# A change to a kernel

A Trainium2 kernel in Tile for eight cores. Each change is traced through the code before it is run; then its result is given, and at the end why.

## The inputs

From the reference program:

~~~python
D_MODEL = 1024
BATCH = 1
SEQ = 256
DEPTH = 1
HEAD_DIM = 64
N_HEADS_NA = 8
N_HEADS_DIL = 8
D_NA = N_HEADS_NA * HEAD_DIM
D_DIL = N_HEADS_DIL * HEAD_DIM
D_MIX = D_NA + D_DIL
GRID_W = 64
NA_ROWS_MAX = 8
NA_COLS = 16
DIL_CONFIGS = ((128, 1), (512, 4), (2048, 16))
Q_BLOCK = 128
PEER_HEADS = 8
PEER_NKEYS = 128
PEER_N = PEER_NKEYS * PEER_NKEYS
PEER_DKEY = 256
PEER_TOPK = 16
PEER_TOKEN_BLOCK = 128
EPS = 1e-6
kernel_name = "hybrid_na_dilated_peer_block"
_drawn_inputs = setup_float32
def setup_float32(seed: int = 0) -> dict:
    key = jax.random.key(0)
    ks = jax.random.split(key, 16)
    f32 = jnp.float32
    L, D = DEPTH, D_MODEL
    def nrm(k, shape, std):
        return jax.random.normal(k, shape, f32) * std
    return {
        "x": nrm(ks[0], (BATCH, SEQ, D), 1.0),
        "c": nrm(ks[1], (BATCH, D), 1.0),
        "ada_w": nrm(ks[2], (L, D, 6 * D), 0.5 * D ** -0.5),
        "ada_b": nrm(ks[3], (L, 6 * D), 0.01),
        "norm1_g": 1.0 + nrm(ks[4], (L, D), 0.02),
        "w_in": nrm(ks[5], (L, D, 3 * D_MIX), D ** -0.5),
        "na_rpb": nrm(ks[6], (L, N_HEADS_NA, 2 * NA_ROWS_MAX - 1, 2 * NA_COLS - 1), 0.1),
        "out_norm_na_g": 1.0 + nrm(ks[7], (L, D_NA), 0.02),
        "out_norm_dil_g": 1.0 + nrm(ks[8], (L, D_DIL), 0.02),
        "w_out": nrm(ks[9], (L, D_MIX, D), D_MIX ** -0.5),
        "norm2_g": 1.0 + nrm(ks[10], (L, D), 0.02),
        "peer_wq": nrm(ks[11], (L, D, PEER_HEADS * PEER_DKEY), D ** -0.5),
        "peer_subkeys": nrm(ks[12], (L, 2, PEER_NKEYS, PEER_DKEY // 2), (PEER_DKEY // 2) ** -0.5),
        "peer_u": nrm(ks[13], (L, PEER_N, D), D ** -0.5),
        "peer_v": nrm(ks[14], (L, PEER_N, D), 1.0),
        "final_g": 1.0 + nrm(ks[15], (D,), 0.02),
    }
def setup_float32(seed=0):
    import zlib
    import numpy as np
    out = dict(_drawn_inputs(seed))
    spreads = {}
    factors = {'norm1_g': 4.169,
     'na_rpb': 2.865,
     'out_norm_na_g': 69.623,
     'out_norm_dil_g': 71.765,
     'final_g': 23.04,
     'norm2_g': 17.964}
    for name, (base, spread) in spreads.items():
        noise = np.random.default_rng([zlib.crc32(name.encode()), seed]).standard_normal(out[name].shape)
        drawn = base * np.exp(spread * noise) if base else spread * noise
        out[name] = __import__('jax').numpy.asarray(drawn.astype(out[name].dtype))
    for name, factor in factors.items():
        out[name] = (out[name] * factor).astype(out[name].dtype)
    return out
def setup_inputs():
    return {k: jnp.asarray(v).astype(jnp.bfloat16) for k, v in setup_float32(0).items()}
~~~

## The kernel

This version passes the check below. Parts that the changes do not touch are left out, as marked.

~~~python
from contextlib import ExitStack
import numpy as np
import ml_dtypes
import concourse.bass as bass
import concourse.tile as tile
from concourse import mybir
F32 = mybir.dt.float32
F16 = mybir.dt.float16
BF16 = mybir.dt.bfloat16
I32 = mybir.dt.int32
U16 = mybir.dt.uint16
AF = mybir.ActivationFunctionType
OP = mybir.AluOpType
AX = mybir.AxisListType
GROUPS = [list(range(8))]
# ... lines 16 to 29 left out
def _bias_table():
# ... lines 31 to 33 left out
    mult = (dist <= 64) * 1.0 + (dist % 4 == 0) + (dist % 16 == 0)
    logm = np.where(mult > 0, np.log(np.maximum(mult, 1e-9)), NEG)
# ... lines 36 to 43 left out
    me = np.broadcast_to(np.eye(8).astype(bf).view(np.uint16)[:, None, :], (8, 128, 8))
    return np.ascontiguousarray(np.concatenate([dil, na, me], axis=2)).reshape(1024, 584)
def kernel(tc, ins, outs):
    nc = tc.nc
    tbias = nc.inline_tensor(_bias_table(), name="tab_bias")
    out = outs[0]
    pid = nc.partition_id()
    v, s, g, pe, sy = nc.vector, nc.scalar, nc.gpsimd, nc.tensor, nc.sync
    ET = mybir.EngineType
    def after(inst, dep, why="bulk load behind an exchange"):
        tc.add_manual_dep(inst.ins, dep.ins.name,
                          mybir.DependencyInfo(mybir.DependencyClass.Sync, mybir.DependencyReason.DATA), reason=why)
        return inst
    with ExitStack() as st:
        cst = st.enter_context(tc.sbuf_pool(name="cst", bufs=1))
        big = st.enter_context(tc.sbuf_pool(name="big", bufs=1))
        wk = st.enter_context(tc.sbuf_pool(name="wk", bufs=1))
        rot = st.enter_context(tc.sbuf_pool(name="rot", bufs=2))
        upl = st.enter_context(tc.sbuf_pool(name="upl", bufs=5))
        pst = st.enter_context(tc.psum_pool(name="pst", bufs=2))
        psm = st.enter_context(tc.psum_pool(name="psm", bufs=2))
        psg = st.enter_context(tc.psum_pool(name="psg", bufs=2))
        st.enter_context(tc.manual_schedule(engines={ET.PE, ET.Activation, ET.DVE, ET.SP}))
        def exchange(dst, src, ready_behind, **pat):
            with tc.collective(replica_groups=GROUPS, shared_outs=[dst], sems=1) as cc:
                for signal in cc.barrier_signals:
                    tc.add_manual_dep(signal, ready_behind.ins.name, mybir.DependencyInfo(
                        mybir.DependencyClass.Sync, mybir.DependencyReason.DATA), reason="apart from the transposes")
                (recv,) = cc.sems
                inc = cc.remote_dma_broadcast_einops(dst, src, remote_sem=recv, **pat)
                cc.wait_inc(recv, inc, acquire=[dst])
        def exchanges(items):
            with tc.collective(replica_groups=GROUPS, shared_outs=[i[0] for i in items], sems=len(items)) as cc:
                incs = [cc.remote_dma_broadcast_einops(d, x, remote_sem=sem, **pat)
# ... lines 78 to 83 stand in the diff
        sy.dma_start(out=xa[:, 0, :], in_=ins["x"][0][0:128, :])
        s.dma_start(out=ct[:], in_=ins["c"].rearrange("o p -> p o"))
        s.preload_act_table_set("natural_log_exp_and_others")
        adaw = big.tile([128, 6144], BF16, name="adaw", tag="adaw")
        adsrc = ins["ada_w"][0]
        sy.dma_start(out=adaw[:, 0:2048], in_=adsrc[:, 0:2048])
        sy.dma_start(out=xa[:, 1, :], in_=ins["x"][0][128:256, :])
        vrow = cst.tile([56, 128], BF16, name="vrow")
        sy.dma_start(out=vrow[0:48, :], in_=ins["ada_b"].rearrange("o (k p) -> (o k) p", p=128))
        sy.dma_start(out=vrow[48:56, :], in_=ins["norm1_g"].rearrange("o (k p) -> (o k) p", p=128))
        win = big.tile([128, 8, 6, 64], BF16, name="win", tag="r3")
        wsrc = ins["w_in"].rearrange("o (k p) (c n) -> p (o k) c n", p=128, n=512)
        def load_win_b(a, b, k0, k1):
            return sy.dma_start(out=win[:, k0:k1, 2 * a + b, :], in_=wsrc[:, k0:k1, 3 * b + a, bass.ds(pid * 64, 64)])
        def load_win(a):
            for b in range(2):
                load_win_b(a, b, 0, 8)
        load_win_b(0, 0, 0, 8)
        load_win_b(0, 1, 0, 6)
        dif = cst.tile([128, 128], I32, name="dif")
        g.iota(dif[:], pattern=[[1, 128]], base=0, channel_multiplier=-1)
        sumi = cst.tile([128, 128], I32, name="sumi")
        g.iota(sumi[:], pattern=[[1, 128]], base=0, channel_multiplier=1)
        par = cst.tile([16, 128], I32, name="par")
        g.iota(par[:], pattern=[[0, 128]], base=0, channel_multiplier=1)
        zero = cst.tile([128, 256], BF16, name="zero")
        v.memset(zero[:], 0.0)
        def warm(n, pool=psg, tag="g"):
            wp = pool.tile([128, 256], F32, name="wp", tag=tag)
            for _ in range(n):
                pe.matmul(wp[:], lhsT=zero[:, 0:128], rhs=zero[:], start=True, stop=True)
        warm(6)
        identb = cst.tile([128, 128], BF16, name="identb")
        v.tensor_scalar(out=identb[:], in0=dif[:], scalar1=0, scalar2=None, op0=OP.is_equal)
        ident16 = cst.tile([128, 128], F16, name="ident16")
# ... lines 119 to 123 left out
        ident64 = cst.tile([128, 128], F16, name="ident64")
        v.tensor_scalar(out=ident64[:], in0=ident16[:], scalar1=DIL_SCALE, scalar2=None, op0=OP.mult)
# ... lines 126 to 133 left out
        code = cst.tile([128, 78], I32, name="code")
# ... lines 135 to 137 left out
        iotaA = cst.tile([128, 16, 16], F16, name="iotaA")
# ... lines 139 to 154 left out
        v.tensor_scalar(out=sg[:], in0=ct[:], scalar1=-1.0, scalar2=80.0, op0=OP.mult, op1=OP.min)
        def rpow(dst, ss):
            t = rot.tile(list(ss.shape), F32, name="lnt")
            s.activation(out=t[:], in_=ss, func=AF.Ln, bias=epst[0:ss.shape[0], :])
            s.activation(out=dst, in_=t[:], func=AF.Exp, scale=-0.5)
# ... lines 160 to 163 left out
        warm(6, pst, "t")
# ... lines 165 to 167 left out
        diag = wk.tile([128, 2, 128], F16, name="diag")
        def modulate(lo, n, act=False):
            ps = psm.tile([128, n], F32, name="mps", tag="m")
            for f in range(n):
                fc = 128 * (lo + f)
                last = pe.matmul(ps[:, f:f + 1], lhsT=adaw[:, fc:fc + 128], rhs=sc16[:], start=True, stop=True)
            mine = wk.tile([128, n], F32, name="mymod%d" % lo)
            s.activation(out=mine[:], in_=ps[:], func=AF.Copy) if act else v.tensor_copy(out=mine[:], in_=ps[:])
            got = last
            parts = wk.tile([128, 8, n], F32, name="mod8_%d" % lo)
            return got, parts, (parts[:], mine[:], dict(repeat="R p f -> S p R f"))
# ... lines 179 to 182 left out
        def mod_sum(dst, parts, lo, n):
            v.tensor_reduce(out=dst, in_=parts[:].rearrange("p r f -> p f r"), axis=AX.X, op=OP.add)
            return v.tensor_tensor(out=dst, in0=dst, in1=vec[:, lo:lo + n], op=OP.add)
        junk = big.tile([128, 2, 1024], BF16, name="junk", tag="wout")
        sc16 = cst.tile([128, 1], F16, name="sc16")
        def silu():
# ... lines 189 to 191 left out
            v.tensor_tensor(out=sc16[:], in0=sg[:], in1=ct[:], op=OP.mult)
        def squares(b):
            s.activation(out=junk[:, b, 0:512], in_=xa[:, b, 0:512], func=AF.Square, accum_out=ssx[:, b, 0:1])
            v.scalar_tensor_tensor(out=junk[:, b, 512:1024], in0=xa[:, b, 512:1024], scalar=1.0, in1=xa[:, b, 512:1024],
                                   op0=OP.mult, op1=OP.mult, accum_out=ssx[:, b, 1:2])
            if b == 0:
                silu()
            v.tensor_scalar(out=ss1[:, b:b + 1], in0=ssx[:, b, 1:2], scalar1=1.0 / 1024, scalar2=EPS, op0=OP.mult, op1=OP.add)
            s.activation(out=ss1[:, b:b + 1], in_=ssx[:, b, 0:1], func=AF.Ln, bias=ss1[:, b:b + 1], scale=1.0 / 1024)
            s.activation(out=r0[:, b:b + 1], in_=ss1[:, b:b + 1], func=AF.Exp, scale=-0.5)
        def diagonal(b):
            v.tensor_scalar(out=diag[:, b, :], in0=identb[:], scalar1=r0[:, b:b + 1], scalar2=None, op0=OP.mult)
        CK = range(8)
        xTp = [(psm if j % 2 == 0 else psg).tile([128, 2, 256], F32, name="xTp%d" % j, tag="s" if j % 2 == 0 else "g")
# ... lines 206 to 212 left out
        got_my, parts1, m_exchange = modulate(0, 16)
        exchanges([m_exchange])
        squares(1)
        vec = cst.tile([128, 72], F32, name="vec")
        vps = pst.tile([128, 56], BF16, name="vps", tag="t")
# ... lines 218 to 226 left out
        v.scalar_tensor_tensor(out=A1[:], in0=modA[:, 8:16], scalar=1.0, in1=vec[:, 48:56], op0=OP.add, op1=OP.mult)
# ... lines 228 to 231 left out
        after(load_win_b(0, 1, 6, 8), got_my)
        load_win(1)
        sy.dma_start(out=rpb[:], in_=bass.AP(rh.tensor, 4 * 31 - 48, [[1, 64], [31, 7], [1, 64]]))
        bias = big.tile([128, 584], U16, name="bias", tag="bias")
        sy.dma_start(out=bias[:], in_=tbias[bass.ds(pid * 128, 128), :])
        load_win(2)
        dilb = bias[:, 0:512].bitcast(F16).rearrange("p (b k) -> p b k", b=2)
# ... lines 239 to 244 left out
        hT = big.tile([128, 8, 256], F16, name="hT", tag="r2")
        for k in CK:
            i = xTp[k // 2][:, k % 2, :]
            if (k // 2) % 2 == 0:
                hT_inst = v.tensor_scalar(out=hT[:, k, :], in0=i, scalar1=A1[:, k:k + 1], scalar2=modA[:, k:k + 1],
                                          op0=OP.mult, op1=OP.add)
            else:
                s.activation(out=hT[:, k, :], in_=i, func=AF.Identity, scale=A1[:, k:k + 1], bias=modA[:, k:k + 1])
        iotaT = cst.tile([128, 128, 16], F16, name="iotaT")
        iota_inst = g.iota(iotaT[:], pattern=[[1, 128], [0, 16]], base=0, channel_multiplier=0,
               allow_small_or_imprecise_dtypes=True)
        tc.add_manual_dep(iota_inst.ins, hT_inst.ins.name,
                          mybir.DependencyInfo(mybir.DependencyClass.NoSync, mybir.DependencyReason.DATA),
                          reason="not ahead of the exchanges")
        sps = [[(psm if h == 0 else psg).tile([128, 256], F32, name="sp%d%d" % (h, b), tag="s" if h == 0 else "g")
                for b in range(2)] for h in range(2)]
        pps = [psm.tile([128, 256], F32, name="pp%d" % j, tag="m") for j in range(2)]
        qk = [wk.tile([128, 256], F16, name="qk%d" % j) for j in range(2)]
        vv = wk.tile([128, 2, 128], F16, name="vv")
        oT = wk.tile([128, 256], F16, name="oT")
# ... lines 265 to 268 left out
        v_evac = [pst.tile([128, 128], F32, name="ppv", tag="t") for _ in range(2)]
# ... lines 270 to 278 left out
        s.activation(out=qk[0][:], in_=pps[0][:], func=AF.Copy, scale=0.125)
# ... lines 280 to 283 left out
        for b in range(2):
            for half in range(2):
                lo = 3 - 2 * b - half
                pe.matmul(sps[0][b][64 * half:64 * half + 64, :], lhsT=flip[0:64, 0:64],
# ... lines 288 to 295 left out
        for h in (1, 0):
            for b in range(2):
                mx = wk.tile([128, 1], F32, name="mx%d%d" % (h, b))
                v.tensor_reduce(out=mx[:], in_=sps[h][b][:], axis=AX.X, op=OP.max, negate=True)
                p = wk.tile([128, 256], F16, name="p%d%d" % (h, b))
# ... lines 301 to 305 left out
        def scale_p(h, b):
            p = ps_[h, b]
            v.tensor_scalar(out=p[:], in0=p[:], scalar1=sms[h, b][:], scalar2=None, op0=OP.mult)
# ... lines 309 to 318 left out
        for b in range(2):
            s.activation(out=vv[:, b, :], in_=v_evac[b][:], func=AF.Copy)
        ptp1 = psm.tile([128, 2, 2, 128], F16, name="ptp1", tag="m")
        ptp0 = [(psm, psg)[b].tile([128, 2, 128], F16, name="ptp0%d" % b, tag="mg"[b]) for b in range(2)]
        mod2 = psg.tile([128, 24], F32, name="mps", tag="g")
# ... lines 324 to 327 left out
        pTs = [wk.tile([128, 2, 2, 128], F16, name="pT%d" % h) for h in range(2)]
        s.activation(out=pTs[1][:], in_=ptp1[:], func=AF.Copy)
# ... lines 330 to 332 left out
        s.activation(out=mine_b[:], in_=mod2[:], func=AF.Copy)
        parts2 = wk.tile([128, 8, 24], F32, name="mod8_16")
        m2_exchange = (parts2[:], mine_b[:], dict(repeat="R p f -> S p R f"))
# ... lines 336 to 342 left out
        v.tensor_scalar(out=oT[:], in0=ops[:], scalar1=ogf[:], scalar2=None, op0=OP.mult)
        vx = pst.tile([128, 272], BF16, name="vx", tag="t")
# ... lines 345 to 349 left out
        s.activation(out=vec[:, 56:72], in_=vx[:, 0:16], func=AF.Copy)
        xcT = wk.tile([128, 256], BF16, name="xcT")
        s.activation(out=xcT[:], in_=vx[:, 16:272], func=AF.Copy)
        warm(2, pst, "t")
# ... lines 354 to 357 left out
        oall = big.tile([128, 8, 256], F16, name="oall", tag="r0")
        ss16 = wk.tile([16, 256], BF16, name="ss16")
        exchanges([m2_exchange] + [(oall[64 * h:64 * h + 64], oT[64 * h:64 * h + 64, :],
                                    dict(repeat="R (a b) f -> S (R a) b f", sizes=dict(a=8))) for h in range(2)] + [
                   (ss16[:], ssb[:], dict(repeat="R p f -> S (R p) f"))])
        skT = cst.tile([128, 2, 128], BF16, name="skT")
        skp = psm.tile([128, 2, 128], BF16, name="skp", tag="s")
        for j in range(2):
            pe.transpose(skp[:, j, :], subk[:, j, :], identb[:])
        v.tensor_copy(out=skT[:].rearrange("p q (m j) -> p j q m", j=2), in_=skp[:].rearrange("p j (q m) -> p j q m", q=2))
        Uq = [upl.tile([128, 4, 1024], BF16, name="uq") for _ in range(2)]
        us = ins["peer_u"].rearrange("o (a b) d -> a (o b) d", a=128)
        vs = ins["peer_v"].rearrange("o (a b) d -> a (o b) d", a=128)
        bulk = []
        def load_rows(dst, src, il, dep=None, c0=0, c1=1024):
            d = sy.dma_start(out=dst[:, il % 4, c0:c1], in_=src[:, bass.ds(pid * 16 + il, 1), c0:c1])
            if dep is not None:
                after(d, dep)
            if len(bulk) >= 3 and c1 != 256:
                after(d, bulk[-3], "paced bulk load")
            bulk.append(d)
        wq = big.tile([128, 8, 256], BF16, name="wq", tag="wq")
        for il in range(6):
            load_rows(Uq[il // 4], us, il, got_o if il == 3 else None)
        sy.dma_start(out=wq[:], in_=ins["peer_wq"].rearrange("o (k p) n -> p (o k) n", p=128))
        UT = big.tile([128, 16, 8, 128], BF16, name="UT")
        gl = big.tile([128, 16, 256], F16, name="gl")
        done_t = [0]
        Vq = []
        def load_v():
            del bulk[:]
            Vq.extend(upl.tile([128, 4, 1024], BF16, name="uq") for _ in range(4))
            for c0, n in ((0, 512), (512, 256), (768, 256)):
                for il in range(0, 16, 1024 // n):
                    d = sy.dma_start(out=Vq[il // 4][:, il % 4:il % 4 + 1024 // n, c0:c0 + n],
# ... lines 393 to 399 stand in the diff
        uts = []
        def u_transposes_pe(il, halves=(0, 1)):
            done_t[0] = il + halves[-1]
            for hf in halves:
                pool, tag = (psg, "g") if wide[0] and il % 2 else (pst, "t")
                ut = pool.tile([128, 4, 128], BF16, name="ut", tag=tag)
                for c in range(4):
                    cc_ = 4 * hf + c
                    pe.transpose(ut[:, c, :], Uq[il // 4][:, il % 4, 128 * cc_:128 * cc_ + 128], identb[:])
                uts.append((il, hf, ut))
        def u_evac(ev):
            for e in ev:
                il, hf, ut = uts.pop(0)
                if e == "v":
                    v.tensor_copy(out=UT[:, il, 4 * hf:4 * hf + 4, :], in_=ut[:])
                else:
                    s.activation(out=UT[:, il, 4 * hf:4 * hf + 4, :], in_=ut[:], func=AF.Copy)
        def u_transposes(ev, upto):
            while done_t[0] < upto:
                u_transposes_pe(done_t[0])
                u_evac(ev)
        u_transposes("ss", 1)
        modB = cst.tile([128, 24], F32, name="modB")
        mod_sum(modB[:], parts2, 16, 24)
        G1, SH2, SC2 = modB[:, 0:8], modB[:, 8:16], modB[:, 16:24]
        mine2 = wk.tile([128, 2, 8], F32, name="mine2")
        A2 = mine2[:, 1, :]
        v.scalar_tensor_tensor(out=A2, in0=SC2, scalar=1.0, in1=vec[:, 56:64], op0=OP.add, op1=OP.mult)
        v.tensor_copy(out=mine2[:, 0, :], in_=G1)
        v.tensor_tensor(out=mine2[:], in0=mine2[:], in1=myhot.unsqueeze(1).broadcast_to([128, 2, 8]), op=OP.mult)
        own2 = cst.tile([128, 2], F32, name="own2")
        v.tensor_reduce(out=own2[:], in_=mine2[:], axis=AX.X, op=OP.add)
        h2n = wk.tile([128, 8, 264], F16, name="h2n")
        v.tensor_copy(out=h2n[:, :, 256], in_=SH2)
        u_transposes("vv", 2)
        dG = wk.tile([128, 128], F16, name="dG")
        v.tensor_scalar(out=dG[:], in0=ident16[:], scalar1=own2[:, 0:1], scalar2=None, op0=OP.mult)
# ... lines 437 to 441 left out
        for k in range(8):
            for h in range(2):
                sl = slice(64 * h, 64 * h + 64)
                pe.matmul(yps[h][:], lhsT=wcol[sl, k, :], rhs=oall[sl, k, :], start=(k == 0), stop=(k == 7))
# ... lines 446 to 452 left out
        tw = [wk.tile([128, 256], F16, name="tw%d" % h) for h in range(2)]
        for h in range(2):
            v.tensor_tensor(out=tw[h][:], in0=yps[h][:], in1=r1[h][:], op=OP.mult)
        pe.matmul(x2p[:], lhsT=identb[:], rhs=xcT[:], start=True, stop=False)
        u_transposes_pe(2)
        for h in range(2):
            pe.matmul(x2p[:], lhsT=dG[:], rhs=tw[h][:], start=False, stop=(h == 1))
        u_evac("sv")
        h2o = wk.tile([128, 256], F16, name="h2o")
        sq2 = wk.tile([128, 256], BF16, name="sq2")
        s.activation(out=h2o[:], in_=x2p[:], func=AF.Copy, scale=own2[:, 1:2])
        s.activation(out=sq2[:], in_=x2p[:], func=AF.Square)
        u_transposes_pe(3)
        u_transposes_pe(4)
        ss2p = psm.tile([1, 256], F32, name="ss2p", tag="m")
        pe.matmul(ss2p[:], lhsT=ones[:, 0:1], rhs=sq2[:], start=True, stop=True)
        u_evac("vv")
        v.tensor_copy(out=x2[:], in_=x2p[:])
        ss2b = wk.tile([1, 256], BF16, name="ss2b")
        got_h = v.tensor_copy(out=ss2b[:], in_=ss2p[:])
        u_evac("ss")
        u_transposes_pe(5)
        qbp = psm.tile([128, 2], F32, name="qbp", tag="s")
        for q in range(2):
            for c in range(8):
                pe.matmul(qbp[:, q:q + 1], lhsT=wq[:, c, 128 * q:128 * q + 128], rhs=h2n[:, c, 256:257],
                          start=(c == 0), stop=(c == 7))
        u_evac("vv")
        qb = cst.tile([128, 2], F32, name="qb")
        v.tensor_copy(out=qb[:], in_=qbp[:])
        warm(3, psm, "s")
        h2T = big.tile([128, 8, 256], F16, name="h2T", tag="r1")
        ss8 = wk.tile([8, 256], BF16, name="ss8")
        xnew = wk.tile([128, 8, 32], F32, name="xnew")
        exchanges([(h2T[:], h2o[:], dict(repeat="R p f -> S p R f")),
                   (ss8[:], ss2b[:], dict(repeat="R p f -> S (R p) f")),
                   (xnew[:], x2[:], dict(rearrange="R p (S t) -> S p R t"))])
        transposed = []
# ... lines 491 to 496 stand in the diff
            ap_ = psm.tile([128, 257], F32, name="ap", tag="m")
            for c in range(8):
                pe.matmul(ap_[:], lhsT=UT[:, il, c, :], rhs=h2n[:, c, 0:257], start=(c == 0), stop=(c == 7))
            ub = rot.tile([128, 1], F32, name="ub")
            s.activation(out=ub[:], in_=ap_[:, 256:257], func=AF.Copy)
            s.activation(out=gl[:, il, :], in_=ap_[:, 0:256], func=AF.Gelu, bias=ub[:])
        load_v()
        r2 = wk.tile([128, 256], F16, name="r2")
        r2p = psm.tile([128, 256], F32, name="r2p", tag="m")
        pe.matmul(r2p[:], lhsT=one8[:], rhs=ss8[:], start=True, stop=True)
        rpow(r2[:], r2p[:])
        s.preload_act_table_set("gelu_and_others")
        qT = wk.tile([128, 2, 256], F16, name="qT")
        qf = wk.tile([128, 2, 256], F32, name="qf", tag="w2b")
# ... lines 511 to 519 stand in the diff
            o = qT[:, q, :].rearrange("p (h r t) -> p r h t", h=2, r=8)
# ... lines 521 to 527 stand in the diff
                pe.matmul(scp[:, q, b, :], lhsT=qT[:, q, 128 * b:128 * b + 128], rhs=skT[:, q, :], start=True, stop=True)
        ge = wk.tile([128, 2, 16], F32, name="ge")
        def route():
            scs = wk.tile([128, 4, 128], I32, name="scs", tag="w2c")
            v.scalar_tensor_tensor(out=scs[:], in0=scp[:].rearrange("p q b n -> p (q b) n").bitcast(I32), scalar=-128,
                                   in1=iota7[:].unsqueeze(1).broadcast_to([128, 4, 128]),
                                   op0=OP.bitwise_and, op1=OP.bitwise_or)
            top = wk.tile([128, 2, 2, 16], F32, name="top")
            topf = top[:].rearrange("p q b a -> p (q b) a")
            x0 = scs[:].bitcast(F32)
            x1 = wk.tile([128, 4, 128], F32, name="x1", tag="w2a")
            for i in range(4):
                v.max(out=topf[:, i, 0:8], in_=x0[:, i, :])
            for i in range(4):
                v.match_replace(out=x1[:, i, :], in_to_replace=topf[:, i, 0:8], in_values=x0[:, i, :], imm_value=-3.0e38)
            for i in range(4):
                v.max(out=topf[:, i, 8:16], in_=x1[:, i, :])
            tix = wk.tile([128, 4, 16], I32, name="tix")
            v.tensor_scalar(out=tix[:], in0=topf.bitcast(I32), scalar1=127, scalar2=None, op0=OP.bitwise_and)
            tixb = wk.tile([128, 4, 16, 16], F16, name="tixb", tag="w2d")
            g.tensor_copy(out=tixb[:], in_=tix[:].unsqueeze(3).broadcast_to([128, 4, 16, 16]))
            cand = wk.tile([128, 2, 78], F32, name="cand")
            for (o, a0, na, nb) in ((0, 0, 2, 16), (32, 2, 2, 5), (42, 4, 12, 3)):
                v.tensor_tensor(out=cand[:, :, o:o + na * nb].rearrange("p b (x y) -> p b x y", y=nb),
                                in0=top[:, 0, :, a0:a0 + na].unsqueeze(3).broadcast_to([128, 2, na, nb]),
                                in1=top[:, 1, :, 0:nb].unsqueeze(2).broadcast_to([128, 2, na, nb]), op=OP.add)
            ci = cand[:].bitcast(I32)
            v.scalar_tensor_tensor(out=ci, in0=ci, scalar=-256, in1=code[:].unsqueeze(1).broadcast_to([128, 2, 78]),
                                   op0=OP.bitwise_and, op1=OP.bitwise_or)
            best = wk.tile([128, 2, 16], F32, name="best")
            c1 = wk.tile([128, 2, 78], F32, name="c1")
            for b in range(2):
                v.max(out=best[:, b, 0:8], in_=cand[:, b])
            for b in range(2):
# ... lines 562 to 569 left out
            v.tensor_scalar(out=pa[:, 1], in0=bi, scalar1=15, scalar2=None, op0=OP.bitwise_and)
            paf = wk.tile([128, 4, 16], F16, name="paf")
            v.tensor_copy(out=paf[:], in_=pa[:].rearrange("p q b j -> p (q b) j"))
            gd = wk.tile([128, 2, 16], F32, name="gd")
            return paf, gd, tixb
        identf = wk.tile([128, 128], F32, name="identf")
        def route2(paf, gd, tixb):
            v.tensor_scalar(out=gd[:], in0=ge[:], scalar1=-1.0, scalar2=1.0, op0=OP.mult, op1=OP.add)
            eq = wk.tile([128, 4, 16, 16], F16, name="eq", tag="w2b")
            v.tensor_tensor(out=eq[:], in0=paf[:].unsqueeze(2).broadcast_to([128, 4, 16, 16]),
                            in1=iotaA[:].unsqueeze(1).broadcast_to([128, 4, 16, 16]), op=OP.is_equal)
            late = v.reciprocal(out=gd[:], in_=gd[:])
            v.tensor_tensor(out=eq[:], in0=eq[:], in1=tixb[:], op=OP.mult)
            v.scalar_tensor_tensor(out=ge[:], in0=ge[:], scalar=1.0, in1=gd[:], op0=OP.add, op1=OP.mult)
            v.tensor_tensor(out=eq[:, :, 0:8], in0=eq[:, :, 0:8], in1=eq[:, :, 8:16], op=OP.add)
            gz = wk.tile([128, 2], F32, name="gz")
            v.tensor_reduce(out=gz[:], in_=ge[:], axis=AX.X, op=OP.add)
            v.tensor_tensor(out=eq[:, :, 0:4], in0=eq[:, :, 0:4], in1=eq[:, :, 4:8], op=OP.add)
            v.reciprocal(out=gz[:], in_=gz[:])
            v.tensor_tensor(out=eq[:, :, 0:2], in0=eq[:, :, 0:2], in1=eq[:, :, 2:4], op=OP.add)
            pk = wk.tile([128, 2, 3, 16], F16, name="pk")
            v.tensor_copy(out=identf[:], in_=identb[:])
            v.tensor_tensor(out=pk[:, :, 2, :], in0=ge[:], in1=gz[:].unsqueeze(2).broadcast_to([128, 2, 16]), op=OP.mult)
            v.tensor_tensor(out=pk[:, :, 0:2, :].rearrange("p b q j -> p q b j"),
                            in0=eq[:, :, 0].rearrange("p (q b) j -> p q b j", b=2),
                            in1=eq[:, :, 1].rearrange("p (q b) j -> p q b j", b=2), op=OP.add)
            return pk, late
        def send_route(pk, behind):
            pkp = psg.tile([48, 256], F16, name="pkp", tag="g")
            for b in range(2):
                pe.transpose(pkp[:, 128 * b:128 * b + 128], pk[:, b].rearrange("p a b -> p (a b)"), ident16[:])
            pks = wk.tile([48, 8, 2, 16], F16, name="pks")
            got_route = v.tensor_copy(out=pks[:], in_=pkp[:].rearrange("p (b s t) -> p s b t", b=2, s=8))
# ... lines 603 to 609 stand in the diff
        el = wk.tile([128, 16, 32], F16, name="el")
        lo = wk.tile([128, 32], F16, name="lo")
        hi = wk.tile([128, 32], F16, name="hi")
        def one_hots(b, rt):
            if b == 0:
                v.tensor_scalar(out=hi[:], in0=rt[:, 1, :], scalar1=16392.5, scalar2=None, op0=OP.add)
                v.scalar_tensor_tensor(out=lo[:], in0=rt[:, 1, :], scalar=16400.0, in1=hi[:], op0=OP.add, op1=OP.subtract)
            sl = slice(16 * b, 16 * b + 16)
            v.scalar_tensor_tensor(out=eh[:, :, sl], in0=iotaT[:, 0:128:16, :], scalar=16400.0,
                                   in1=hi[:, sl].unsqueeze(1).broadcast_to([128, 8, 16]), op0=OP.add, op1=OP.is_equal)
            v.tensor_tensor(out=el[:, :, sl], in0=lo[:, sl].unsqueeze(1).broadcast_to([128, 16, 16]),
# ... lines 621 to 695 stand in the diff
                self.name, self.t0, self.n = name, t0, n
                self.xg = wk.tile([128, 2, n, 4], BF16, name="xg" + name)
                self.sq = {} if name == "a" else wk.tile([128, 8, n, 4], BF16, name="sqf" + name)
                self.cs = psg.tile([4 * n, 1], F32, name="cs" + name, tag="g")
                self.where = (pool, tag)
            def multiply(self, a, b, c0, c1, ev, then={}):
                n, w = c1 - c0, b - a
                nm = "%s_%d_%d" % (self.name, a, c0)
                ypart = wk.tile([128, 8, n, w], BF16, name="ypart" + nm)
                for c in range(c0, c1):
                    yp = psm.tile([128, 8 * w], F32, name="yp", tag="ms"[c // 2 % 2])
                    for il in range(16):
                        pe.matmul(yp[:], lhsT=Vq[il // 4][:, il % 4, 128 * c:128 * c + 128],
                                  rhs=Wv[:, il, :, a // 16, a % 16:a % 16 + w], start=(il == 0), stop=(il == 15))
                    src = yp[:].rearrange("p (s t) -> p s t", t=w)
                    if ev[c - c0] == "s":
                        s.activation(out=ypart[:, :, c - c0, :], in_=src, func=AF.Copy, scale=G2[:, c:c + 1])
                    else:
                        v.tensor_scalar(out=ypart[:, :, c - c0, :], in0=src, scalar1=G2[:, c:c + 1], scalar2=None,
                                        op0=OP.mult)
                    if c in then:
                        then[c]()
                return send(ypart[:].rearrange("p s c t -> p (s c t)"), rearrange="R p (S f) -> S p R f")
            def residual(self, a, b, c0, c1):
                self.ysum = psm.tile([128, (b - a) * (c1 - c0)], F32, name="ysum", tag="m")
                pe.matmul(self.ysum[:], lhsT=identf[:], rhs=xnew[:, c0:c1, a:b], start=True, stop=False)
            def finish(self, a, b, c0, c1, yall, on_pe, between=None):
                n, w, sl, tl = c1 - c0, b - a, slice(c0, c1), slice(a - self.t0, b - self.t0)
                if on_pe:
                    for r in range(8):
                        pe.matmul(self.ysum[:], lhsT=identb[:], rhs=yall[:, r, :], start=False, stop=(r == 7))
                    x3 = self.ysum[:].rearrange("p (c t) -> p c t", t=w)
                else:
# ... lines 729 to 733 left out
                    v.tensor_tensor(out=x3, in0=x3, in1=xnew[:, sl, a:b], op=OP.add)
# ... lines 735 to 738 left out
                else:
                    s.activation(out=self.sq[:, sl, tl, :], in_=x3.unsqueeze(3).broadcast_to([128, n, w, 4]), func=AF.Square)
                gf = vec[:, 64 + c0:64 + c1].unsqueeze(2).broadcast_to([128, n, w])
                pair = lambda ap: ap.rearrange("p (k q) t -> p k q t", q=2)
                v.tensor_tensor(out=self.xg[:, :, tl, c0 // 2:c1 // 2].rearrange("p q t k -> p k q t"), in0=pair(x3),
                                in1=gf.rearrange("p (k q) t -> p k q t", q=2), op=OP.mult)
            def sums(self, c0, c1):
                for c in range(c0, c1):
                    pe.matmul(self.cs[:], lhsT=self.sq[:, c].rearrange("p t k -> p (t k)"),
                              rhs=ones[:, 0:1], start=(c == 0), stop=(c == 7))
            def fold(self, a, c0):
                sq = self.sq[a, c0]
                w = sq.shape[2]
                self.sq[a, c0] = wk.tile([128, w], F32, name="sqs%d_%d" % (a, c0))
                v.tensor_reduce(out=self.sq[a, c0][:], in_=sq[:].rearrange("p c t -> p t c"), axis=AX.X, op=OP.add)
            def folded(self):
                n = self.n
                self.both = both = wk.tile([128, n, 4], BF16, name="sqboth")
                spread = lambda t: t[:].unsqueeze(2).broadcast_to([128, t.shape[1], 4])
                v.tensor_tensor(out=both[:, 0:16], in0=spread(self.sq[0, 0]), in1=spread(self.sq[0, 4]), op=OP.add)
                v.tensor_copy(out=both[:, 16:n], in_=spread(self.sq[16, 0]))
            def folded_sums(self):
                pe.matmul(self.cs[:], lhsT=self.both[:].rearrange("p t k -> p (t k)"), rhs=ones[:, 0:1], start=True, stop=True)
            def flips(self):
                pool, tag = self.where
                self.fp = [pool.tile([4 * self.n, 128], BF16, name="fp%s%d" % (self.name, q), tag=tag) for q in range(2)]
                for q in range(2):
                    pe.transpose(self.fp[q][:], self.xg[:, q].rearrange("p t k -> p (t k)"), identb[:])
            def norm(self):
                self.r3 = wk.tile([4 * self.n, 1], F32, name="r3_" + self.name)
                rpow(self.r3[:], self.cs[:])
            def store(self):
                fo = wk.tile([4 * self.n, 256], BF16, name="fo" + self.name)
                v.tensor_scalar(out=fo[:, 0:128], in0=self.fp[0][:], scalar1=self.r3[:], scalar2=None, op0=OP.mult)
                s.activation(out=fo[:, 128:256], in_=self.fp[1][:], func=AF.Copy, scale=self.r3[:])
                self.fall = send(fo[:], repeat="R p f -> S p R f")
            def write(self, eng):
# ... lines 776 to 784 stand in the diff
                                             5: lambda: A.finish(0, 16, 4, 8, yb, False), 6: lambda: A.fold(0, 4)})
        yd = B.multiply(CUT, 32, 0, 6, "ssssss", {3: lambda: A.finish(16, CUT, 0, 8, yc, False),
                                                 4: lambda: (A.fold(16, 0), A.folded())})
        yf = B.multiply(CUT, 32, 6, 8, "sv")
        A.folded_sums()
        A.norm()
        A.flips()
        B.residual(CUT, 32, 6, 8)
        B.finish(CUT, 32, 0, 6, yd, False, A.store)
        B.finish(CUT, 32, 6, 8, yf, True)
        B.sums(0, 6)
        B.sums(6, 8)
# ... lines 797 to 802 stand in the diff
~~~

## The check

Each version is built for the chip and then run in the instruction-level simulator with its race detector on. The run must end, and the outputs must be finite and agree with the reference within bounds. A version can fail by a data race, a semaphore race, a deadlock, NaN or inf, wrong values, a read of memory that it has not written, or a refusal by the build. The simulator fills memory that was never written with NaN and refuses most reads of bytes that still belong to an earlier tile. Tile gives a tile its slot at its first write; tiles of one tag take their slots in the order in which the code first writes them, while other ready work may be reordered; a deadlock over slots is found when the kernel is built.

## Change 1, to the kernel above

~~~diff
--- before.py
+++ after.py
@@ -78,6 +78,15 @@
                         for (d, x, pat), sem in zip(items, cc.sems)]
                 for (d, x, pat), sem, inc in zip(items, cc.sems, incs):
                     cc.wait_inc(sem, inc, acquire=[d])
+        def open_sends(lands):
+            held = ExitStack()
+            cc = held.enter_context(tc.collective(replica_groups=GROUPS, shared_outs=lands, sems=len(lands)))
+            slots = list(cc.sems)
+            def send(dst, src, **pat):
+                sem = slots.pop(0)
+                inc = cc.remote_dma_broadcast_einops(dst, src, remote_sem=sem, **pat)
+                cc.wait_inc(sem, inc, acquire=[dst])
+            return held, slots, send
         ct = cst.tile([128, 1], BF16, name="ct")
         subk = cst.tile([128, 2, 128], BF16, name="subk")
         xa = big.tile([128, 2, 1024], BF16, name="xa", tag="r1")
@@ -393,7 +402,7 @@
                                      in_=vs[:, bass.ds(pid * 16 + il, 1024 // n), c0:c0 + n])
                     if len(bulk) == 1:
                         after(d, transposed[-1])
-                    elif len(bulk) in (6, 7, 8, 9):
+                    elif len(bulk) in (5, 6, 7, 12, 13, 14, 15):
                         after(d, bulk[-3], "paced bulk load")
                     bulk.append(d)
         wide = [True]
@@ -491,6 +500,8 @@
         for il, n in ((6, 2), (8, 4), (12, 4)):
             d = sy.dma_start_transpose(out=UT[:, il:il + n].rearrange("p i c e -> p (i c) e"),
                                        in_=us[:, bass.ds(pid * 16 + il, n), :].rearrange("a i d -> a (i d)"))
+            if il == 6:
+                after(d, got_h)
             transposed.append(d)
         sy.dma_start(out=adaw[:, 5120:6144], in_=adsrc[:, 5120:6144])
         def a_block(il):
@@ -511,9 +522,10 @@
         def normalise(eng, c0, c1):
             eng.tensor_tensor(out=h2n[:, c0:c1, 0:256], in0=h2T[:, c0:c1, :],
                               in1=r2[:].unsqueeze(1).broadcast_to([128, c1 - c0, 256]), op=OP.mult)
-        normalise(g, 5, 8)
+        normalise(g, 6, 8)
+        normalise(v, 0, 3)
+        normalise(v, 3, 6)
         for q in range(2):
-            normalise(v, q, q + 1)
             pp = psm.tile([128, 256], F32, name="pq", tag="s")
             for c in range(8):
                 pe.matmul(pp[:], lhsT=wq[:, c, 128 * q:128 * q + 128], rhs=h2T[:, c, :], start=(c == 0), stop=(c == 7))
@@ -521,7 +533,7 @@
             v.tensor_tensor(out=qf[:, q, :], in0=pp[:], in1=r2[:], op=OP.mult)
             v.tensor_scalar(out=o, in0=qf[:, q, :].rearrange("p (r h t) -> p r h t", h=2, t=16), scalar1=qb[:, q:q + 1],
                             scalar2=None, op0=OP.add)
-        normalise(v, 2, 5)
+        a_block(0)
         scp = psm.tile([128, 2, 2, 128], F32, name="scp", tag="s")
         for q in range(2):
             for b in range(2):
@@ -603,7 +615,7 @@
             rt = wk.tile([128, 3, 32], F16, name="rt")
             exchange(rt[:], pks[:].rearrange("p s b t -> p (s b t)"), behind,
                      rearrange="R (k j) (S t) -> S (R j) k t", sizes=dict(k=3))
-            after(bulk[3], got_route)
+            after(bulk[2], got_route)
             return rt
         ohs = big.tile([128, 2, 2, 128, 16], F16, name="ohs", tag="wout")
         eh = wk.tile([128, 8, 32], F16, name="eh")
@@ -621,75 +633,77 @@
                             in1=iotaA[:], op=OP.is_equal)
             v.tensor_tensor(out=eh[:, :, sl], in0=eh[:, :, sl],
                             in1=rt[:, 2, sl].unsqueeze(1).broadcast_to([128, 8, 16]), op=OP.mult)
-            for t0 in (0, 8):
+            one_hots_half(b, rt, 0)
+        def one_hots_half(b, rt, half):
+            for t0 in (8 * half,):
                 sl, ts = slice(16 * b + t0, 16 * b + t0 + 8), slice(t0, t0 + 8)
                 v.tensor_tensor(out=ohs[:, b, 0, :, ts], in0=rt[:, 0, sl].unsqueeze(1).broadcast_to([128, 128, 8]),
                                 in1=iotaT[:, :, ts], op=OP.is_equal)
                 v.tensor_tensor(out=ohs[:, b, 1, :, ts].rearrange("p (h l) t -> p h l t", l=16),
                                 in0=eh[:, :, sl].unsqueeze(2).broadcast_to([128, 8, 16, 8]),
                                 in1=el[:, :, sl].unsqueeze(1).broadcast_to([128, 8, 16, 8]), op=OP.mult)
-        gss = [big.tile([128, 128, 16], F16, name="gs%d" % b, tag="r%d" % b) for b in range(2)]
-        def gate_matrix(b, tqs, ev):
-            gs = gss[b]
-            for tq in tqs:
-                pool, tag = ((psg, "g"), (pst, "t"))[tq // 2]
+        gss = [big.tile([128, 2, 128, 8], F16, name="gs%d" % b, tag="r%d" % b) for b in range(2)]
+        grs = [big.tile([128, 2, 8, 16, 8], F16, name="gr%d" % b, tag="r%d" % (2 + b)) for b in range(2)]
+        def gate_matrix(b, half, send_gates):
+            gs, gr = gss[b][:, half], grs[b][:, half]
+            for q in range(2):
+                pool, tag = ((psg, "g"), (pst, "t"))[half]
                 gp = pool.tile([128, 4, 128], F32, name="gp", tag=tag)
                 for tl in range(4):
-                    t = 4 * tq + tl
+                    t = 8 * half + 4 * q + tl
                     pe.matmul(gp[:, tl, :], lhsT=ohs[:, b, 0, :, t], rhs=ohs[:, b, 1, :, t], start=True, stop=True)
-                o, i = gs[:, :, 4 * tq:4 * tq + 4], gp[:].rearrange("p t x -> p x t")
-                last = v.tensor_copy(out=o, in_=i) if ev[tq] == "v" else s.activation(out=o, in_=i, func=AF.Copy)
-            if 3 not in tqs:
-                return None
-            after(bulk[10 + 3 * b], last)
-            gr = big.tile([128, 8, 16, 16], F16, name="gr%d" % b, tag="r%d" % (2 + b))
-            exchanges([m3_exchange][b:] + [(gr[:].rearrange("p r i t -> p r (i t)"), gs[:].rearrange("p x t -> p (x t)"),
-                                            dict(rearrange="R p (S f) -> S p R f"))])
-            return gr
+                last = s.activation(out=gs[:, :, 4 * q:4 * q + 4], in_=gp[:].rearrange("p t x -> p x t"), func=AF.Copy)
+            if b == 0 and half:
+                after(bulk[8], last)
+            send_gates(gr.rearrange("p r i t -> p r (i t)"), gs.rearrange("p x t -> p (x t)"),
+                       rearrange="R p (S f) -> S p R f")
         W = big.tile([128, 16, 256], F16, name="W")
         Wv = W[:].rearrange("p i (r h t) -> p i r h t", h=2, t=16)
         glv = gl[:].rearrange("p i (r h t) -> p i r h t", h=2, t=16)
-        def weigh(iq, b, gr):
-            sl = slice(4 * iq, 4 * iq + 4)
-            v.tensor_tensor(out=Wv[:, sl, :, b, :], in0=gr[:, :, sl, :].rearrange("p r i t -> p i r t"),
-                            in1=glv[:, sl, :, b, :], op=OP.mult)
+        def weigh(b, half):
+            for iq in range(4):
+                sl, ts = slice(4 * iq, 4 * iq + 4), slice(8 * half, 8 * half + 8)
+                v.tensor_tensor(out=Wv[:, sl, :, b, ts], in0=grs[b][:, half, :, sl, :].rearrange("p r i t -> p i r t"),
+                                in1=glv[:, sl, :, b, ts], op=OP.mult)
         parts_r = route()
-        for il in range(3):
+        for il in range(1, 4):
             a_block(il)
-        a_block(3)
+        for il in range(4, 7):
+            a_block(il)
         s.activation(out=ge[:], in_=ge[:], func=AF.Tanh, scale=0.5)
         pk, behind = route2(*parts_r)
-        for il in range(4, 9):
+        for il in range(7, 10):
             a_block(il)
         rts = send_route(pk, behind)
+        _, parts3, m3_exchange = modulate(40, 8, True)
+        gate_lands = [parts3[:]] + [grs[b][:, h] for b in range(2) for h in range(2)]
+        gate_sends, gate_slots, send_gates = open_sends(gate_lands)
+        send_gates(*m3_exchange[:2], **m3_exchange[2])
         one_hots(0, rts)
+        one_hots_half(0, rts, 1)
+        for il in range(10, 14):
+            a_block(il)
+        gate_matrix(0, 0, send_gates)
+        a_block(14)
+        gate_matrix(0, 1, send_gates)
         one_hots(1, rts)
-        for il in range(9, 13):
-            a_block(il)
-        _, parts3, m3_exchange = modulate(40, 8, True)
-        gr0 = gate_matrix(0, (0, 1, 2, 3), "ssss")
-        a_block(13)
-        a_block(14)
         G2 = cst.tile([128, 8], F32, name="G2")
         mod_sum(G2[:], parts3, 40, 8)
-        gate_matrix(1, (0, 1), "ssss")
+        weigh(0, 0)
+        weigh(0, 1)
         a_block(15)
-        for iq in range(4):
-            weigh(iq, 0, gr0)
-        gr1 = gate_matrix(1, (2, 3), "ssss")
+        gate_matrix(1, 0, send_gates)
+        one_hots_half(1, rts, 1)
         s.preload_act_table_set("natural_log_exp_and_others")
         CUT = 24
         lands = [wk.tile([128, 8, n], BF16, name="yall%d" % n_) for n_, n in enumerate((64, 64, 8 * (CUT - 16), 6 * (32 - CUT), 2 * (32 - CUT)))]
         lands += [big.tile([n, 8, 256], BF16, name="fall%d" % n, tag=tag) for n, tag in ((4 * CUT, "adaw"), (128 - 4 * CUT, "wout"))]
-        last_sends = ExitStack()
-        cc = last_sends.enter_context(tc.collective(replica_groups=GROUPS, shared_outs=[t[:] for t in lands],
-                                                    sems=len(lands)))
-        slots = list(zip(lands, cc.sems))
         def send(src, **pat):
-            dst, sem = slots.pop(0)
-            inc = cc.remote_dma_broadcast_einops(dst[:], src, remote_sem=sem, **pat)
-            cc.wait_inc(sem, inc, acquire=[dst[:]])
+            dst = lands[sent[0]]
+            sent[0] += 1
+            last_send[0](dst[:], src, **pat)
             return dst
+        sent, last_send = [0], []
         class Part:
             def __init__(self, name, t0, t1, pool, tag):
                 n = t1 - t0
@@ -776,9 +790,16 @@
                 rows = out[0].rearrange("(r t) (k f) -> (t k) r f", t=32, k=4)
                 eng.dma_start(out=rows[4 * self.t0:4 * (self.t0 + self.n)], in_=self.fall[:])
         A = Part("a", 0, CUT, pst, "t")
-        ya = A.multiply(0, 16, 0, 4, "vsvs")
-        for iq in range(4):
-            weigh(iq, 1, gr1)
+        def rest_of_gates():
+            gate_matrix(1, 1, send_gates)
+            gate_sends.close()
+            held, _, go = open_sends([t[:] for t in lands])
+            last_send.append(go)
+            weigh(1, 0)
+            weigh(1, 1)
+            return held
+        opened = []
+        ya = A.multiply(0, 16, 0, 4, "vsvs", {1: lambda: opened.append(rest_of_gates())})
         yb = A.multiply(0, 16, 4, 8, "vsvs")
         B = Part("b", CUT, 32, psm, "s")
         yc = A.multiply(16, CUT, 0, 8, "svsvsvsv", {2: lambda: A.finish(0, 16, 0, 4, ya, False), 3: lambda: A.fold(0, 0),
@@ -797,6 +818,6 @@
         B.norm()
         B.flips()
         B.store()
-        last_sends.close()
+        opened[0].close()
         A.write(sy)
         B.write(sy)
~~~

### Trace

1. Hunks in order.
- `open_sends`: a collective held open. Each `send` pops a semaphore, sends and waits at once.
- `load_v`: pacing set becomes (5,6,7,12,13,14,15).
- Transposes: the `il == 6` one gets `after(d, got_h)`.
- Normalising: Pool takes 6..8, DVE 0..3 and 3..6. `a_block(0)` now stands before `scp`.
- `send_route`: `after(bulk[2], got_route)`.
- One-hots split into halves. `gss` becomes [128,2,128,8] (tags r0, r1), `grs` [128,2,8,16,8] (tags r2, r3).
- `gate_matrix(b, half, ...)`: PSUM "g" for half 0, "t" for half 1. `weigh(b, half)` covers four `iq`.
- Main sequence reordered: `a_block`s, a five-semaphore gate collective, earlier `weigh(0, ...)`.
- `send` goes through `last_send[0]`. `rest_of_gates` runs inside `A.multiply`. The close becomes `opened[0].close()`.

2. Bulk loads. The counts are 8 for (0,512), 4 for (512,256) and 4 for (768,256), so the indices are 0..15. `bulk[2]` and `bulk[8]` exist. Index 5 waits on index 2, index 12 on 9, and index 15 on 12. SP issues in order, so `bulk[2]` blocks SP until `got_route`. Does `got_route` need a later SP instruction? It needs `pk`, from `scp` and `route`; their printed loads, `wq` among them, and the transposes precede `load_v`. `bulk[8]` waits for the last evacuation of gate matrix (0,1), which needs `rt` and `ohs` and no V rows. There is no cycle.

3. `after(d, got_h)`: `got_h = v.tensor_copy(out=ss2b[:], in_=ss2p[:])` stands earlier in the text, and nothing in it needs SP work issued later. The order is only tightened.

4. Normalise cover: 0..3, 3..6 and 6..8 make all eight chunks. Column 256 comes from `v.tensor_copy(out=h2n[:, :, 256], in_=SH2)`. `a_block(0)` reads `h2n[:, c, 0:257]` after these writes, and `UT[:, 0]` came from `u_transposes("ss", 1)`. Its `ap` tile is 257*4 = 1028 bytes, within one bank, on tag "m" behind `r2p`, which `rpow` frees. `scp` reuses an "s" slot freed by the `qf` multiply on DVE, which does not wait for `scp`. This place is sound.

5. Gate shapes. `gs` is [128,128,8], flat 1024. With S=8, f=128, which is 16 columns by 8 tokens. `gr` is [128,8,16,8], giving "p r (i t)" = [128,8,128]. The two agree. For half 1, q=0, t runs 8..11 and writes `gs[:, :, 0:4]`; q=1 writes 4:8. The token of `weigh` is `slice(8 * half, 8 * half + 8)`, which matches. The byte size per gs or gr tile stays at 4096.

6. One-hots. `one_hots(0)` writes `eh`, `el`, then half 0 (tokens 0..7); `one_hots_half(0, rts, 1)` writes tokens 8..15. Batch 1 does likewise before `gate_matrix(1, 1)`. `gate_matrix(0, 0)` reads only tokens 0..7, and `gate_matrix(0, 1)` follows the second half. Every `ohs` slice read is written first.

7. Semaphores. `gate_lands` has 1 + 4 entries; the sends are m3, (0,0), (0,1), (1,0), (1,1), in the same order, so five pops from five slots. `lands` has seven entries, for ya, yb, yc, yd, yf and the two `fall` tiles: 4*16=64, 4*16=64, 8*8=64, 6*8=48, 2*8=16. `last_send` is filled by `then[1]` at c=1, before the `send` that ends `multiply` at c=3. All cores send item k before waiting on it, so no cross-core cycle appears. Matching of the shared view with the rearranged one is builder behaviour that is not printed; the bytes are the same.

8. Slots. `fall32` takes tag "wout" from `ohs`. `gate_matrix(1, 1, ...)` is emitted before the second `open_sends`, so the last `ohs` readers precede it. `gss[1]` takes "r1" from `h2T`, whose printed readers, `normalise` and the `pq` matmuls, stand earlier. Inside `rest_of_gates` the DVE waits for gates (1,0) and (1,1); these need PE matmuls, ACT copies and Pool sends, all ahead of the wait and independent of later DVE work. The order holds.

9. The `a_block` list against its readers. Emitted: 0; 1,2,3; 4,5,6; 7,8,9; then after `one_hots(0)` 10,11,12,13; then 14; then 15. All sixteen occur once. Question: is every row of `gl` written when `weigh` reads it? The new text reads:
   - `gate_matrix(0, 1, send_gates)`
   - `one_hots(1, rts)`
   - `mod_sum(G2[:], parts3, 40, 8)`
   - `weigh(0, 0)`
   - `weigh(0, 1)`
   - `a_block(15)`

10. `weigh(0, 0)` by hand. iq=0 has sl=0..3, written by blocks 0..3. iq=2 has sl=8..11, written. iq=3 has `sl = slice(12, 16)`, so it reads `glv[:, 12:16, :, 0, 0:8]`, with il=15 in it. The only printed writer of `gl[:, 15, :]` is `s.activation(out=gl[:, il, :], ..., func=AF.Gelu, ...)` in `a_block(15)`, on the next line after both weighs.

11. Could dependency tracking put block 15 first? Dependencies follow the traced order, so the read is seen first and the later write becomes a write after a read: ACT must wait for DVE. Both engines are in the manual schedule as well. The read therefore always precedes the write.

12. What lies in those bytes? `gl = big.tile([128, 16, 256], F16, name="gl")` has its own tag with one buffer and no printed earlier tenant. Rows 0..14 have been written, row 15 never. The previous text had `a_block(15)` ahead of the loop `weigh(iq, 0, gr0)`; the swap removed that. `weigh(0, 1)` reads row 15 for tokens 8..15 in the same state.

13. Downstream: the product goes to `W[:, 15, :]` for b=0, and `A.multiply(0, 16, ...)` sums il=0..15 from `Wv`. NaN would spread to the whole first half of the tokens. Nothing rewrites W for b=0 after block 15.

14. Remaining place: `opened[0].close()` has its entry, since the lambda appends what `rest_of_gates` returns. B's multiplies read `Wv` for b=1 after `weigh(1, *)`, when row 15 is written. No second fault is found.

15. Weighing. The one fault is certain on every schedule: DVE reads row 15 of `gl` before any instruction writes it. The first symptom should be that read of unwritten bytes. That read comes before any NaN in the output, so the read class ranks above the NaN class. The forecast is a failure by an uninitialised read in `weigh(0, 0)` at iq=3.

Verdict before the run: it reads memory that it has not written, or goes out of bounds (chance of passing: 3 in 100).

### Result

The version read memory that it had not written, or went out of bounds.

~~~text
concourse.bass_interp.WorkerFailure: Worker process crashed during simulation: 1 (exit code 1), 3 (exit code 1), 4 (exit code 1), 5 (exit code 1), 6 (exit code 1), 7 (exit code 1), 8 (exit code 1)
Worker 1 raised RuntimeError: Attempt to read data for sbuf tensor gl_504 (id: 79) accessed memory that's partially uninitialized
(The other workers' errors are in this exception's `raised`, and on stderr.)
~~~

## Trying a fix

Steps 9 to 12 found this fault. Worker 1's message names `gl_504`, the tensor `gl`, as partially uninitialized: `weigh(0, 0)` reads row 15 before `a_block(15)` writes it. The repair must put that block before both weighs of batch 0; the batch 1 weighs already follow it.

~~~diff
--- before.py
+++ after.py
@@ -690,7 +690,7 @@
         G2 = cst.tile([128, 8], F32, name="G2")
         mod_sum(G2[:], parts3, 40, 8)
+        a_block(15)
         weigh(0, 0)
         weigh(0, 1)
-        a_block(15)
         gate_matrix(1, 0, send_gates)
         one_hots_half(1, rts, 1)
~~~

All sixteen rows of `gl` are then written before any weigh. `a_block` issues only PE and ACT work and the weighs only DVE work, so each engine keeps its own order; only the dependency on row 15 turns round. Block 15 needs nothing from the weighs, so no cycle or further space arises. The remaining risk is a second fault in the two held-open collectives or the reordered slots, which the early stop would have hidden. Chance of passing: 80 in 100.

The patched version passed the check.

The run confirms that writing `gl` row 15 before both weighs cures the fault; the patched version was not run on a chip. `a_block(15)` and the two weighs that it passed use different engines, so PE, ACT and DVE each keep their printed order. DVE's weighing of rows 12 to 15 now waits for the last Gelu, an order that the data need. Only the place of the batch 0 weighs ahead of block 15 is given up, and no other printed place needs the same mend.

## Why change 1 failed

Dependencies follow the order in which the code is traced: a write that stands behind a read waits for it and cannot supply it. The original kernel was protected by its text, which put `a_block(15)` before the loop `weigh(iq, 0, gr0)`. A chip would be harmed as well (not run): the multiply would take whatever bytes row 15 held into `W`, which `A.multiply` sums over all sixteen `il`.

The trace in hindsight. The forecast was right, by the real cause. Steps 9 and 10 decided it: they list the emission order and run `weigh(0, 0)` to iq=3. Step 11 closes the escape that tracking might put block 15 first.

Two steps are false in part. Step 13 says that NaN would spread to "the whole first half of the tokens". `Wv` splits the columns as `(r h t)`, so b=0 is the first 16 of each core's 32 tokens, which is half of all tokens but not the first half of the sequence. Step 1 says each `send` "sends and waits at once". `cc.wait_inc` executes nothing here; it declares the count, and later accesses of `acquire=[dst]` on this core wait.

Step 12 leans on "no printed earlier tenant"; the message's wording settles that the bytes were unwritten. Step 7 left the matching of the shared views to unprinted builder behaviour. The patched version keeps those views, the pacing set and the slots, and passes, so those doubts do not fail the check.

To carry over. When producer calls such as `a_block` are interleaved anew with a consumer that loops over all their rows, list the rows that the consumer's slice covers at each trip, the last included, and check that the writer of every row stands earlier in the text.
